# A change to a kernel

A Trainium2 kernel in raw Bass. Each change is traced through the code before it is run; then its result is given, and at the end why.

## The inputs

From the reference program:

~~~python
D_MODEL = 1024
BATCH = 1
SEQ = 256
DEPTH = 2
DEC_BATCH = 8
DEC_SEQ = 1
PAST_LEN = 2048
PAGE_SIZE = 128
N_AB_LAYERS = (DEPTH + 1) // 2
N_C_LAYERS = DEPTH // 2
CHUNK = 64
GLA_HEADS = 4
GLA_DK = D_MODEL // 2 // GLA_HEADS
GLA_DV = D_MODEL // GLA_HEADS
GLA_KEY = GLA_HEADS * GLA_DK
GLA_VAL = GLA_HEADS * GLA_DV
GLA_RANK = 16
GLA_NORMALIZER = 16.0
SSD_INNER = D_MODEL
SSD_HEADDIM = 64
SSD_HEADS = SSD_INNER // SSD_HEADDIM
SSD_STATE = 128
SSD_GROUPS = 2
SSD_CONV = 4
SSD_CONV_DIM = SSD_INNER + 2 * SSD_GROUPS * SSD_STATE
HG_EXPAND = 128
HG_HEADS = D_MODEL // HG_EXPAND
HG_F = HG_HEADS * HG_EXPAND
HG_I = D_MODEL
HG_DI = HG_I // HG_HEADS
N_EXPERTS = 16
N_GROUPS = 4
EXPERTS_PER_GROUP = N_EXPERTS // N_GROUPS
TOP_K = 2
D_FF_EXPERT = 512
ALPHA = (2 * DEPTH) ** 0.25
BETA = (8 * DEPTH) ** -0.25
EPS = 1e-5
AB_SPLITS = (GLA_KEY, GLA_KEY, GLA_VAL, GLA_VAL, GLA_RANK, SSD_INNER, SSD_CONV_DIM, SSD_HEADS)
AB_IN = sum(AB_SPLITS)
C_IN = sum(C_SPLITS)
~~~

The reference program's inputs, by name, type and shape:

~~~text
x_prompt: float32 [1, 256, 1024]
x_sample: float32 [8, 1, 1024]
state_gla: float32 [1, 8, 4, 128, 256]
state_ssd: float32 [1, 8, 16, 128, 64]
state_conv: float32 [1, 8, 3, 1536]
state_hgrn: float32 [1, 8, 8, 128, 128]
w_in_ab: float32 [1, 1024, 5664]
w_gk2: float32 [1, 16, 512]
b_gk2: float32 [1, 512]
gla_norm_w: float32 [1, 256]
conv_w: float32 [1, 4, 1536]
conv_b: float32 [1, 1536]
dt_bias: float32 [1, 16]
a_log: float32 [1, 16]
d_skip: float32 [1, 16]
ssd_norm_w: float32 [1, 1024]
w_out_ab: float32 [1, 2048, 1024]
w_in_c: float32 [1, 1024, 4096]
lower_bounds: float32 [2, 1024]
hg_norm_w: float32 [1, 128]
w_out_c: float32 [1, 1024, 1024]
router_w: float32 [1024, 16]
router_bias: float32 [16]
w_gate: float32 [2, 16, 1024, 512]
w_up: float32 [2, 16, 1024, 512]
w_down: float32 [2, 16, 512, 1024]
ln1_w: float32 [2, 1024]
ln1_b: float32 [2, 1024]
ln2_w: float32 [2, 1024]
ln2_b: float32 [2, 1024]
~~~

## The kernel

This version passes the check below. Parts that the changes do not touch are left out, as marked.

~~~python
# ... lines 1 to 3 stand in the diff
F32 = mybir.dt.float32
ALU = mybir.AluOpType
ACT = mybir.ActivationFunctionType
AX = mybir.AxisListType.X
P = 128
D = 1024
DC = D // P
NP = 256
NB = 8
T = NP + NB
DEPTH = 2
ALPHA = (2 * DEPTH) ** 0.25
EPS = 1e-5
C = 64
NC = NP // C
CS = 128
NCS = NP // CS
E_N, E_G, E_K, FF = 16, 4, 2, 512
SLOTS = 6
SLOT_W = 4096
HEAD_SCALE = 128 ** -0.5
SSD_HEADS = 16
CAP = 64
PCAP = CAP - NB
PLIM = PCAP
DR = 64
NORM_GLA, NORM_SSD, NORM_HG = 256, 512, 128
BIG = 1.0e30
V_BGK, V_GLAN, V_SSDN, V_LN1W, V_LN1B, V_LN2W, V_LN2B, V_HGN, V_LB = 0, 4, 6, 14, 30, 46, 62, 78, 79
V_N = 95
FORGET0, VAL0, OGATE0 = 8, 16, 24
C_AHEAD = [FORGET0 + h for h in range(8)] + [0, VAL0, 1, VAL0 + 1]
C_LATER = [c for h in (0, 2, 4) for c in (h + 2, VAL0 + h + 2, OGATE0 + h // 2, h + 3, VAL0 + h + 3)]
C_ORDER = C_AHEAD + C_LATER + [OGATE0 + h for h in range(3, 8)]
C_FEED = (2, 2, 1, 2, 2, 1, 2, 2, 0, 2, 2, 2)
C_POINTS = [12] + [(DC * 12 + sum(C_FEED) * h + at) // DC
                   for h in range(8) for at in (sum(C_FEED[:4]), sum(C_FEED[:7]), sum(C_FEED))]
ROUTER_W = 32
VEC_N = V_N + DC * ROUTER_W + E_N + 8
Q0, K0, VV0, G0, Z0, XS0, B0, C0 = 0, 4, 8, 16, 24, 32, 40, 42
AB_CHUNKS = 44
AB_ORDER = [Q0, K0, VV0, VV0 + 1, Q0 + 1, K0 + 1, VV0 + 2, VV0 + 3,
            Q0 + 2, K0 + 2, VV0 + 4, VV0 + 5, B0, C0,
            XS0, Q0 + 3, K0 + 3, VV0 + 6, VV0 + 7, XS0 + 1,
            XS0 + 2, XS0 + 3, B0 + 1, C0 + 1, G0, G0 + 1,
            XS0 + 4, XS0 + 5, G0 + 2, G0 + 3, XS0 + 6, XS0 + 7,
            Z0, Z0 + 1, Z0 + 2, Z0 + 3, G0 + 4, G0 + 5,
            G0 + 6, G0 + 7, Z0 + 4, Z0 + 5, Z0 + 6, Z0 + 7]
AB_AHEAD, AB_GLA, AB_SSD = 6, 8, 32
HEAD_FEED = (4, 4, 4, 5, 4, 4, 4, 4, 4, 4, 4, 3)
# ... lines 54 to 61 stand in the diff
        return 128 * c
    return (3088 + 128 * (c - Z0)) if c < XS0 else 4112 + 128 * (c - XS0)
def trunk_program(nc, ins, outs):
    (x_cols, st_gla, st_ssd, state_conv, st_hgrn, w_ab, w_small, w_gk2, vectors, conv_cols, heads16, w_oab, w_c,
     w_oc, w_gate, w_up, w_down) = ins
    (y_cols, gla_p, ssd_p, conv_rows, hg_p, gla_s, ssd_s, conv_old, hg_s) = outs
    with ExitStack() as ctx:
        def sb(name, shape, dt=F32):
            return ctx.enter_context(nc.sbuf_tensor(name, shape, dt))
        sems = {}
        def sem(name):
            if name not in sems:
                sems[name] = ctx.enter_context(nc.semaphore(name))
            return sems[name]
        bank = [ctx.enter_context(nc.psum_tensor(f"bank{i}", [P, 512], F32)) for i in range(8)]
        ring = sb("ring", [P, SLOTS, SLOT_W])
        xT = sb("xT", [P, DC, T])
        A = sb("A", [P, AB_CHUNKS, T])
        W = sb("W", [P, 10880])
        ident = sb("ident", [P, P])
        ones = sb("ones", [P, P])
        mean_ones = sb("mean_ones", [P, P])
        causal = sb("causal", [P, P])
        restart = sb("restart", [P, NP])
        vecs = sb("vecs", [P, VEC_N])
        cols = vecs[:, 0:V_N]
        router = vecs[:, V_N:V_N + DC * ROUTER_W].rearrange("p (c e) -> p c e", e=ROUTER_W)
        rbias = vecs[:, V_N + DC * ROUTER_W:V_N + DC * ROUTER_W + E_N]
        dskip = vecs[:, V_N + DC * ROUTER_W + E_N:VEC_N]
        small = sb("small", [16, 4])
# ... lines 92 to 124 left out
        def conv_acc(c):
            return A[:, Z0 + 2 + CONV.index(c) % 6, :]
        def gate_tanh(c):
            i = GATED.index(c) % 8
# ... lines 129 to 136 left out
        def chunk_copied(eng, *which):
            eng.wait_ge(sem("in0_copied"), max(AB_ORDER.index(c) for c in which) + 1)
# ... lines 139 to 186 left out
        def normed_chunk(eng, k, c):
            for who, chunk_list in NORM_ADDS.items():
                if c in chunk_list:
                    eng.wait_ge(sem(f"norm_done_{who}"), len(chunk_list) * k + chunk_list.index(c) + 1)
# ... lines 191 to 204 left out
        convout = area(10672, 12, NB + 3)
# ... lines 206 to 208 left out
        def _(sp):
# ... lines 210 to 231 left out
            def fill(n, src):
                if n in EXTRA_FREE:
                    name, value = EXTRA_FREE[n]
                    sp.wait_ge(sem(name), value)
                elif BEFORE[n] >= 0:
                    name, value = last_reader(BEFORE[n])
                    sp.wait_ge(sem(name), value)
                sp.dma_start(place_of(n), src).then_inc(sem(f"slot_filled{PLACE[n]}"), 16)
# ... lines 240 to 272 left out
            for g in range(11):
                fill(AB_IN0 + g, w_ab[g])
                if g == 1:
                    for i in range(2):
                        fill(GLA_ST0 + i, st_gla[i])
                if g == 2:
                    for i in range(2):
                        fill(SSD_ST0 + i, st_ssd[i])
            for g in range(4):
                fill(AB_OUT0 + g, w_oab[g])
            fill_experts(MOE0, 0)
            fill_over(0)
            for g in range(4):
                fill(c_in(g), w_c[g])
            for i in range(2):
                fill(HG_ST0 + i, st_hgrn[i])
            for g in range(4, 8):
                fill(c_in(g), w_c[g])
            for g in range(2):
                fill(C_OUT0 + g, w_oc[g])
# ... lines 293 to 301 left out
        wgk = Aflat[0:16, XS0 * T:XS0 * T + 512]
        lrT = A[0:16, XS0 + 2, :]
# ... lines 304 to 349 left out
        def c_copied(eng, chunk):
            eng.wait_ge(sem("in1_copied"), C_ORDER.index(chunk) + 1)
# ... lines 352 to 389 left out
        def _(pool):
# ... lines 391 to 406 left out
            st.add(pool.affine_select(out=ident[:, :], in_=ident[:, :], compare_op=ALU.not_equal, fill=1.0, base=0,
                                      pattern=[[-1, P]], channel_multiplier=1))
            st.add(pool.affine_select(out=causal[:, :], in_=causal[:, :], compare_op=ALU.is_ge, fill=0.0, base=0,
                                      pattern=[[1, P]], channel_multiplier=-1))
            st.add(pool.affine_select(out=strict[:, :], in_=strict[:, :], compare_op=ALU.is_ge, fill=0.0, base=-1,
# ... lines 412 to 416 left out
            st.add(pool.affine_select(out=four(later), in_=four(later), compare_op=ALU.is_ge, fill=0.0, base=-1,
                                      pattern=[[-1, 4], [1, 4]], channel_multiplier=0))
            st.add(pool.affine_select(out=four(itself), in_=four(itself), compare_op=ALU.not_equal, fill=-BIG, base=0,
# ... lines 420 to 431 left out
            def gate_head_gla(h):
                pool.wait_ge(sem("in0_tanh"), GATED.index(G0 + 2 * h + 1) + 1)
# ... lines 434 to 458 left out
            def gate_z(first, end):
                for c in range(Z0 + first, Z0 + end):
                    pool.wait_ge(sem("in0_tanh"), GATED.index(c) + 1)
                    chunk_copied(pool, c)
                    t, z = gate_tanh(c), A[:, c, :]
                    st.run(pool.tensor_scalar(t, t, 0.5, 0.5, ALU.mult, ALU.add))
                    st.run(pool.tensor_tensor(z, z, t, ALU.mult))
                    pool.sem_inc(sem("z_gated"), 1)
            def decay_ssd(h):
                g, half = h // 2, h % 2
                if h == 0:
                    pool.wait_ge(sem("tm_steps"), 2)
                slot_ready(pool, SSD_ST0 + half)
                for b in range(HALF * half, HALF * (half + 1)):
                    s = ssd_state(g, b)
                    st.add(pool.tensor_tensor(s, s, s_egd[:, b, 8 * g:8 * g + 8].rearrange("p (h o) -> p h o", o=1)
                                              .to_broadcast([P, 8, 64]), ALU.mult))
                st.settle()
            def store_states(n0, heads, dst, name):
                for i in range(2):
                    pool.dma_start(dst[i], place_of(n0 + i)).then_inc(sem(name), 16)
            pool.wait_ge(sem("vectors_loaded"), 32)
            st.run(pool.tensor_scalar(glan_half[:, :], cols[:, V_GLAN:V_GLAN + 2], 0.5, None, ALU.mult))
            pool.dma_start(conv_old, state_conv[0, :, 1:3]).then_inc(sem("conv_stored"), 16)
            for h in range(4):
                decay_ssd(h)
                store_prompt_state(0, h, 256, gla_p)
            gate_head_gla(0)
            prompt_states_stored(4)
            stage_end(pool, 1)
            st.add(pool.memset(s_xdec[:, :], 0.0))
            st.add(pool.memset(s_bmask[:, :, :], 0.0))
            st.settle()
            pool.sem_inc(sem("ssd_rows_cleared"), 1)
            store_states(GLA_ST0, 4, gla_s, "gla_stored")
            gate_head_gla(1)
            pool.dma_start(conv_rows, convout).then_inc(sem("conv_stored"), 16)
            for g in range(2):
                gate_z(4 * g, 4 * g + 4)
                if g == 0:
                    gate_head_gla(2)
                    gate_head_gla(3)
                pool.wait_ge(sem("ssd_prompt_state"), g + 1)
                pool.dma_start(ssd_p[g], s_S[:, 1, :]).then_inc(sem("ssd_p_stored"), 16)
            pool.wait_ge(sem("ssd_state_used"), 2)
            store_states(SSD_ST0, 16, ssd_s, "ssd_stored")
            pool.wait_ge(sem("ssd_p_stored"), 32)
            pool.wait_ge(sem("conv_stored"), 32)
            def expert_start(layer):
                for e in range(4):
                    st.add(pool.tensor_copy(xg[:, e, :, PCAP:CAP], xT[:, :, NP:T]))
                st.settle()
                pool.sem_inc(sem("decode_inputs"), 1)
            def norm_adds(k, bcol):
                for i, c in enumerate(NORM_ADDS["pool"]):
                    pool.wait_ge(sem("norm_scaled"), DC * k + c + 1)
                    pool.tensor_scalar(xT[:, c, :], xT[:, c, :], cols[:, bcol + c:bcol + c + 1], None, ALU.add
                                       ).then_inc(sem("norm_done_pool"), 1)
                pool.wait_ge(sem("norm_done_pool"), k + 1)
            stage_end(pool, 2)
            norm_adds(0, V_LN1B)
            stage_end(pool, 3)
            expert_start(0)
            norm_adds(1, V_LN2B)
            stage_end(pool, 4)
            for h in range(8):
                store_prompt_state(1, h, 128, hg_p)
                if h in (2, 4, 6):
                    gate_head_hg(h // 2 - 1)
            for h in range(3, 8):
                gate_head_hg(h)
            prompt_states_stored(12)
            pool.wait_ge(sem("heads_reads_ready"), 12)
            store_states(HG_ST0, 8, hg_s, "hg_stored")
# ... lines 533 to 541 left out
        def _(pe):
# ... lines 543 to 578 left out
            def gated_heads(layer, nh, dv, qa, ka, va, v_ready, between, fill, tail=lambda: None):
                H0, J = 4 * layer, dv // P
# ... lines 581 to 583 left out
                def turn_v(h):
                    n = H0 + h
# ... lines 586 to 593 left out
                def scores(h):
                    hb, n = head_area(h), H0 + h
# ... lines 596 to 608 left out
                def update(h):
                    hb = head_area(h)
                    pe.wait_ge(sem("heads_kv_copied"), 3 * (H0 + h) + 3)
# ... lines 612 to 624 left out
                def outputs(h):
                    hb, n = head_area(h), H0 + h
# ... lines 627 to 630 left out
                    for i in range(2):
# ... lines 632 to 641 left out
                        if i == 1:
                            mm.then_inc(sem("heads_out_ready"), 1)
                        else:
                            fill(h, 8)
                    pe.wait_ge(sem("heads_queries"), n + 1)
                    pe.wait_ge(sem("heads_dec_updated"), F0 + F * (h + 1))
                    if h + 1 < nh:
# ... lines 649 to 656 left out
                def turn_out(h):
                    n = H0 + h
# ... lines 659 to 673 left out
                scores(0)
                update(0)
                for h in range(nh):
                    decode(h, 0)
                    fill(h, 0)
                    if h + 1 < nh:
                        turn_v(h + 1)
                    fill(h, 1)
                    decode(h, 1)
                    fill(h, 2)
                    if h >= 1:
                        turn_out(h - 1)
                    fill(h, 3)
                    if h + 1 < nh:
                        scores(h + 1)
                    fill(h, 4)
                    decode(h, 2)
                    fill(h, 5)
                    fill(h, 6)
                    decode(h, 3)
                    fill(h, 7)
                    outputs(h)
                    fill(h, 9)
                    if h + 1 < nh:
                        update(h + 1)
                    fill(h, 10)
                    fill(h, 11)
                tail()
                turn_out(nh - 1)
# ... lines 703 to 726 left out
            for g in range(2):
                BT, CT = A[:, B0 + g, :], A[:, C0 + g, :]
                pe.wait_ge(sem("conv_silu"), max(CONV.index(c) for c in (B0 + g, C0 + g, XS0 + 4 * g + 3)) + 1)
# ... lines 730 to 735 left out
                for c in range(NCS):
                    s = slice(c * CS, (c + 1) * CS)
                    for j in range(4):
                        pe.transpose(bank[1 + c][:, j * P:(j + 1) * P], A[:, XS0 + 4 * g + j, s], ident[:, :])
                for j in range(4):
                    pe.transpose(bank[3][0:NB, j * P:(j + 1) * P], A[:, XS0 + 4 * g + j, NP:T], ident[:, :])
# ... lines 742 to 825 left out
            def out_part(m, part):
                slot_ready(pe, AB_OUT0 + m // 2)
                w = slot(AB_OUT0 + m // 2, 16)
                for c in part:
                    src = A[:, (VV0 + c) if c < 8 else (XS0 + c - 8), :]
# ... lines 831 to 1090 left out
        def _(act):
# ... lines 1092 to 1100 left out
                hb, n = head_area(h), 4 * layer + h
                act.wait_ge(sem("heads_g_scanned"), n + 1)
                st.add(act.activation(hb["E2"], hb["E1"], ACT.Exp, scale=-1.0))
                st.add(act.activation(hb["EG"], hb["G"], ACT.Exp))
                st.add(act.activation(hb["EL"], hb["EL"], ACT.Exp))
                st.settle()
                act.activation(hb["E1"], hb["E1"], ACT.Exp).then_inc(sem("heads_exps"), 1)
                act.wait_ge(sem("heads_exps"), n + 1)
            def small_exp():
                act.wait_ge(sem("small_loaded"), 48)
                act.activation(small[:, 2:3], small[:, 1:2], ACT.Exp).then_inc(sem("a_exp"), 1)
            def bound_tanh():
                act.wait_ge(sem("lb_steps"), 2)
                act.activation(lbc[:, 0, :], lbc[:, 2, :], ACT.Tanh, scale=0.5).then_inc(sem("lb_steps"), 1)
            def gate_logs(out, z, n):
                act.wait_ge(sem("gkz_ready"), n)
                st.run(act.activation(out, z, ACT.Abs))
                st.run(act.activation(out, out, ACT.Exp, scale=-1.0))
                act.activation(out, out, ACT.Ln, bias=1.0).then_inc(sem("gates_ln"), 1)
            def dt_exp():
                act.wait_ge(sem("dt_steps"), 1)
                act.activation(dtT[:, 2, :], dtT[:, 1, :], ACT.Exp).then_inc(sem("dt_steps"), 1)
            def take_ab(m):
                c = AB_ORDER[m]
                act.wait_ge(sem("in0_ready"), m + 1)
                if c in GATED:
                    i = GATED.index(c)
                    if i >= 12:
                        act.wait_ge(sem("z_gated"), i - 11)
                    elif i >= 8:
# ... lines 1131 to 1151 stand in the diff
            gate_logs(gka[:, :, :], gkz[:, :, :], 1)
            take_ab(1)
            gate_logs(dtT[:, 1, :], dtT[:, 0, :], 1)
            take_ab(2)
            dt_exp()
            take_ab(3)
            exps(0, 0)
            take_ab(4)
            take_ab(5)
            bound_tanh()
            def gated_heads(layer, nh, dv, between, fill, late_fill):
                H0, J = 4 * layer, dv // P
                per = 512 // dv
                def copy_v(h):
                    hb = head_area(h)
                    act.wait_ge(sem("heads_v_turned"), (H0 + h) + 1)
                    for i in range(NC // per):
                        act.copy(hb["vtm"][0:C, per * i:per * (i + 1), 0:dv],
                                 bank[i][0:C, :].rearrange("p (c v) -> p c v", v=dv)).then_inc(sem("heads_kv_copied"), 1)
                    if per == NC:
                        act.sem_inc(sem("heads_kv_copied"), 1)
                def copy_k(h):
                    hb = head_area(h)
                    act.wait_ge(sem("heads_k_turned"), (H0 + h) + 1)
                    act.copy(hb["ktm"][0:C, :, :], bank[3][0:C, :].rearrange("p (c k) -> p c k", k=P)).then_inc(
                        sem("heads_kv_copied"), 1)
                def squares(h):
                    n = H0 + h
                    act.wait_ge(sem("heads_out_ready"), n + 1)
                    act.activation(HSQ[:, 0:2 * dv], bank[5][:, 0:2 * dv], ACT.Square, scale=dv ** -0.5).then_inc(
# ... lines 1182 to 1185 left out
                def roots(h):
                    n = H0 + h
# ... lines 1188 to 1191 left out
                def place_out(h):
                    o0 = VV0 + 2 * h if layer == 0 else 16 + h
                    act.wait_ge(sem("heads_out_turned"), H0 + h + 1)
# ... lines 1195 to 1205 left out
                st.run(act.activation(decx[:, 0:nh, :], (gkg[:, 0:4, NP:T] if layer == 0 else A[:, 8:16, NP:T]), ACT.Exp))
# ... lines 1207 to 1210 left out
                for h in range(nh):
                    if h + 1 < nh:
                        copy_v(h + 1)
                    fill(h, 0)
                    if h >= 1:
                        place_out(h - 1)
                    if h + 1 < nh:
                        copy_k(h + 1)
                    fill(h, 1)
                    if h + 2 < nh:
                        exps(layer, h + 2)
                    if h + 1 < nh:
                        decay_states(h + 1)
                    late = late_fill(h)
                    next(late)
                    squares(h)
                    next(late)
                    roots(h)
                    next(late)
                place_out(nh - 1)
                act.wait_ge(sem("heads_out_placed"), H0 + nh)
            def copy_decays():
                act.wait_ge(sem("tm_steps"), 1)
                t = bank[6]
                st.add(act.copy(s_tm[:, :, :], t[:, 0:64].rearrange("p (a h) -> p a h", h=16)))
                st.add(act.copy(s_dd[0:NB, :], t[0:NB, 64:80]))
                st.add(act.copy(s_el[:, :, :], t[:, 80:112].rearrange("p (a h) -> p a h", h=16)))
                st.add(act.copy(s_egd[:, :, :], t[:, 112:240].rearrange("p (a h) -> p a h", h=16)))
                st.settle()
                act.sem_inc(sem("tm_steps"), 1)
# ... lines 1241 to 1247 stand in the diff
            st.add(act.activation(s_el[:, :, :], s_el[:, :, :], ACT.Exp))
            st.settle()
            act.sem_inc(sem("w_steps"), 1)
            for g in range(2):
                act.wait_ge(sem("ssd_turned"), g + 1)
                st.add(act.copy(s_bdec[0:NB, :], bank[7][0:NB, 0:P]))
                st.add(act.copy(s_btm[:, :, :], bank[4][:, 256:512].rearrange("p (c k) -> p c k", k=P)))
                st.settle()
# ... lines 1256 to 1263 stand in the diff
                        e = s_E[:, c, 2 * pr:2 * pr + 2, :]
                        st.add(act.activation(e, e, ACT.Exp))
                    if pr in (0, 2):
# ... lines 1267 to 1272 stand in the diff
                st.run(act.copy(s_S[:, 0, :], bank[7][:, :]))
                act.sem_inc(sem("ssd_state0"), 1)
                act.wait_ge(sem("eg_steps"), 2 * g + 1)
                st.run(act.copy(s_eg[:, :], bank[5][:, :]))
                act.sem_inc(sem("eg_steps"), 1)
                for i in range(2):
                    act.wait_ge(sem("ssd_reads_ready"), 2 * g + i + 1)
                    act.copy(s_read[:, i, :], bank[5 + 2 * i][:, :]).then_inc(sem("ssd_reads_copied"), 1)
                    if i == 0:
                        take_ab(m0 + 5)
                act.wait_ge(sem("ssd_gated"), g + 1)
                st.run(act.activation(s_sq[:, :, :], A[:, XS0 + 4 * g:XS0 + 4 * g + 4, :], ACT.Square,
                                      scale=NORM_SSD ** -0.5))
                act.sem_inc(sem("ssd_squared"), 1)
            act.wait_ge(sem("ssd_normed"), 2)
            st.run(act.activation(gkg[:, 0:2, :], gkg[:, 0:2, :], ACT.Ln))
            st.run(act.activation(gkg[:, 0:2, :], gkg[:, 0:2, :], ACT.Exp, scale=-0.5))
            act.sem_inc(sem("ssd_roots"), 1)
            stage_end(act, 2)
            def norm_part(k, bcol, after):
                act.preload_act_table_set("natural_log_exp_and_others")
                for c in range(DC):
                    act.wait_ge(sem("norm_centered"), DC * k + c + 1)
                    act.activation(lnsq[:, c, :], xT[:, c, :], ACT.Square, scale=D ** -0.5).then_inc(
                        sem("norm_squares"), 1)
                act.wait_ge(sem("norm_sum"), 2 * k + 2)
                st.run(act.activation(lnr[:, :], bank[7][:, 0:T], ACT.Ln, bias=eps_col[:, :]))
                act.activation(lnr[:, :], lnr[:, :], ACT.Exp, scale=-0.5).then_inc(sem("norm_roots"), 1)
                for c in NORM_ADDS["act"]:
# ... lines 1302 to 1376 left out
            def take_c(m):
                c = C_ORDER[m]
                func, scale = ((ACT.Silu, 1.0), (ACT.Tanh, 0.5), (ACT.Copy, 1.0), (ACT.Silu, 1.0))[c // 8]
# ... lines 1380 to 1384 left out
            def late_c(h):
                yield
                fill_c(h, 2)
                yield
                yield
# ... lines 1390 to 1403 left out
        def _(dve):
            st = Steps(dve, "dve_steps")
            def tt(out, a, b, op):
                st.run(dve.tensor_tensor(out, a, b, op))
            dve.wait_ge(sem("small_ready"), 2)
            dve.tensor_reduce(quarter[:, :], ident[:, :].rearrange("p (q e) -> p e q", q=4)[:, 0:E_N, :], AX, ALU.add
                              ).then_inc(sem("lb_steps"), 1)
            dve.tensor_copy(lrT[:, :], bank[5][0:16, 0:T]).then_inc(sem("small_copied"), 1)
            dve.tensor_scalar(dtT[:, 0, :], bank[6][0:16, 0:T], small[:, 0:1], None, ALU.add).then_inc(sem("small_copied"), 1)
            dve.wait_ge(sem("vectors_loaded"), 32)
            dve.tensor_tensor(lbc[:, 2, :], cols[:, V_LB + 8:V_LB + 16], cols[:, V_LB:V_LB + 8], ALU.subtract
                              ).then_inc(sem("lb_steps"), 1)
            st.add(dve.tensor_scalar(convc[:, :, 24:29], convc[:, :, 24:29], 0.5, None, ALU.mult))
            for h in range(4):
                dve.wait_ge(sem("gk_ready"), h + 1)
                st.add(dve.tensor_scalar(gkz[:, h, :], bank[h][:, 0:T], cols[:, V_BGK + h:V_BGK + h + 1], None, ALU.add))
            st.settle()
            dve.wait_ge(sem("small_copied"), 2)
            dve.sem_inc(sem("gkz_ready"), 1)
            dve.wait_ge(sem("a_exp"), 1)
            st.run(dve.tensor_scalar(small[:, 2:3], small[:, 2:3], -1.0, None, ALU.mult))
            dve.wait_ge(sem("gates_ln"), 1)
            st.run(dve.tensor_scalar(gkz[:, :, :], gkz[:, :, :], 0.0, 1.0 / 16.0, ALU.min, ALU.mult))
            st.run(dve.scalar_tensor_tensor(gkg[:, :, :], gka[:, :, :], -1.0 / 16.0, gkz[:, :, :], ALU.mult, ALU.add))
            dve.wait_ge(sem("gates_ln"), 2)
            st.run(dve.scalar_tensor_tensor(dtT[:, 0, :], dtT[:, 0, :], 0.0, dtT[:, 1, :], ALU.max, ALU.add))
            st.run(dve.tensor_scalar(dtT[:, 2, :], dtT[:, 0, :], small[:, 2:3], None, ALU.mult))
            for c in range(NCS):
                s = slice(c * CS, (c + 1) * CS)
                st.add(dve.tensor_tensor_scan(dtT[:, 1, s], ones[0:16, 0:CS], dtT[:, 2, s], 0.0, ALU.mult, ALU.add))
# ... lines 1434 to 1446 stand in the diff
                                                    acc[:, sh:NP], ALU.mult, ALU.add))
                    st.add(dve.scalar_tensor_tensor(acc[:, NP:T], old, cc[:, 24 + k:25 + k], acc[:, NP:T],
# ... lines 1449 to 1468 stand in the diff
                H0, J = 4 * layer, dv // P
                per = 512 // dv
                F = NB // per
                F0 = 16 * layer
                v4 = lambda t: t.rearrange("p (c t) -> p c t", t=C)
                def prep(h):
                    hb = head_area(h)
                    st.run(dve.tensor_tensor_scan(hb["G"], restart[:, :], ga(h)[:, 0:NP], 0.0, ALU.mult, ALU.add))
                    G4 = v4(hb["G"])
                    st.add(dve.tensor_tensor(v4(hb["E1"]), G4, G4[:, :, C // 2 - 1:C // 2].to_broadcast([P, NC, C]),
                                             ALU.subtract))
                    st.add(dve.tensor_tensor(v4(hb["EL"]), G4[:, :, C - 1:C].to_broadcast([P, NC, C]), G4, ALU.subtract))
                    st.settle()
                    dve.sem_inc(sem("heads_g_scanned"), 1)
                def prods(h):
                    hb = head_area(h)
                    dve.wait_ge(sem("heads_exps"), (H0 + h) + 1)
                    q_ready(h)
                    q, k = qa(h), ka(h)
                    st.add(dve.scalar_tensor_tensor(hb["E1"], q[:, 0:NP], scale, hb["E1"], ALU.mult, ALU.mult))
                    st.add(dve.tensor_tensor(hb["E2"], k[:, 0:NP], hb["E2"], ALU.mult))
                    st.add(dve.tensor_tensor(hb["EL"], k[:, 0:NP], hb["EL"], ALU.mult))
                    st.add(dve.scalar_tensor_tensor(hb["QD"], q[:, 0:NP], scale, hb["EG"], ALU.mult, ALU.mult))
                    st.settle()
                    dve.sem_inc(sem("heads_prepared"), 1)
                def queries(h):
                    st.run(dve.tensor_scalar(QS[:, h % 2, :], qa(h)[:, NP:T], scale, None, ALU.mult))
                    dve.sem_inc(sem("heads_queries"), 1)
                def mask(h):
                    dve.wait_ge(sem("heads_scores_ready"), (H0 + h) + 1)
# ... lines 1499 to 1502 left out
                def states(h):
                    hb, n = head_area(h), H0 + h
# ... lines 1505 to 1515 left out
                def decode(h, q):
                    if q == 0:
                        dve.wait_ge(sem("heads_decayed"), H0 + h + 1)
# ... lines 1519 to 1523 left out
                                                          ALU.mult, ALU.add)
                        up.then_inc(sem("heads_dec_updated"), 1)
                def sums(h):
                    n = H0 + h
                    for i, squares in enumerate((HSQ, READ)):
                        dve.wait_ge(sem("heads_squared"), 2 * n + i + 1)
                        red = dve.tensor_reduce(hms[:, h % 2, 2 * i:2 * i + 2],
                                                squares[:, 0:2 * dv].rearrange("p (i v) -> p i v", v=dv), AX, ALU.add)
                        st.add(red)
                    st.settle()
                    dve.sem_inc(sem("heads_sums"), 1)
                def scaled(h):
                    dve.wait_ge(sem("heads_roots"), H0 + h + 1)
                    for i in range(2):
                        st.add(dve.tensor_scalar(READ[:, i * dv:(i + 1) * dv], bank[3][:, i * dv:(i + 1) * dv],
                                                 hms[:, h % 2, 2 + i:3 + i], None, ALU.mult))
                    for i in range(2):
                        st.add(dve.tensor_scalar(tokens(layer, dv)[:, i, :], bank[5][:, i * dv:(i + 1) * dv],
                                                 hms[:, h % 2, i:i + 1], None, ALU.mult))
                    st.settle()
                    dve.sem_inc(sem("heads_scaled"), 1)
                def place_reads(h):
                    dve.wait_ge(sem("heads_reads_turned"), H0 + h + 1)
                    dve.tensor_copy(oa(h)[:, :, NP:T], read_turned(layer, J).rearrange("p (j b) -> p j b", j=J)).then_inc(
                        sem("heads_reads_placed"), 1)
                prep(0)
                prep(1)
                prods(0)
                mask(0)
                queries(0)
# ... lines 1554 to 1565 stand in the diff
                    if h + 1 < nh:
# ... lines 1567 to 1581 stand in the diff
                        lambda h: A[:, VV0 + 2 * h:VV0 + 2 * h + 2, :], HEAD_SCALE,
                        lambda h: chunk_copied(dve, Q0 + h, K0 + h), fill_ab)
            stage_end(dve, 1)
            st.run(dve.tensor_tensor(s_w[:, :, :], s_el[:, :, :], s_tm[:, 0:2, :], ALU.subtract))
            dve.sem_inc(sem("w_steps"), 1)
            dve.wait_ge(sem("w_steps"), 2)
            st.run(dve.tensor_tensor(s_w[:, :, :], s_w[:, :, :], s_tm[:, 2:4, :], ALU.mult))
            for g in range(2):
                hs = slice(8 * g, 8 * g + 8)
                def per_head(a, n, w=64):
                    return a.rearrange("p (h o) -> p h o", o=1).to_broadcast([n, 8, w])
                h8 = lambda t: t.rearrange("p (h v) -> p h v", h=8)
                dve.wait_ge(sem("ssd_turned"), g + 1)
                for c in range(NCS):
                    xp = h8(bank[1 + c][:, :])
                    st.add(dve.tensor_tensor(h8(s_xdt[:, c, :]), xp, per_head(s_tm[:, 2 + c, hs], P), ALU.mult))
                    st.add(dve.tensor_tensor(h8(s_xw[:, c, :]), xp, per_head(s_w[:, c, hs], P), ALU.mult))
                dve.wait_ge(sem("ssd_rows_cleared"), 1)
                st.add(dve.tensor_tensor(h8(s_xdec[0:NB, :]), h8(bank[3][0:NB, :]), per_head(s_dd[0:NB, hs], NB), ALU.mult))
                dve.wait_ge(sem("ssd_btm_copied"), g + 1)
                st.add(dve.tensor_tensor(s_g0[:, :, :], bank[4][:, 0:256].rearrange("p (c t) -> p c t", t=P),
                                         causal[:, :].rearrange("p (o t) -> p o t", o=1).to_broadcast([P, NCS, P]), ALU.mult))
                st.add(dve.tensor_tensor(
                    s_bmask[0:NB, :, :], s_bdec[0:NB, :].rearrange("p (o k) -> p o k", o=1).to_broadcast([NB, NB, P]),
                    ident[0:NB, 0:NB].rearrange("p (b o) -> p b o", o=1).to_broadcast([NB, NB, P]), ALU.mult))
                st.settle()
                dve.sem_inc(sem("ssd_tm_copied"), 1)
                def sums_read(of):
                    dve.wait_ge(sem("ssd_square_sums"), of + 1)
                    st.run(dve.tensor_scalar(gkg[:, of, :], bank[3][:, 0:T], EPS, None, ALU.add))
                    dve.sem_inc(sem("ssd_normed"), 1)
                def distances(pr):
                    dve.wait_ge(sem("gbc_ready"), 4 * g + pr + 1)
                    for i in range(2):
                        for c in range(NCS):
                            hh = 2 * pr + i
                            st.add(dve.tensor_scalar(s_E[:, c, hh, :], spread_bank(pr)[:, i * NP + c * CS:i * NP + (c + 1) * CS],
# ... lines 1619 to 1629 stand in the diff
                decode_states(0)
# ... lines 1631 to 1638 stand in the diff
                for c in range(NCS):
                    st.run(dve.tensor_tensor(s_E[:, c, :, :], s_E[:, c, :, :],
                                             s_g0[:, c, :].rearrange("p (o t) -> p o t", o=1).to_broadcast([P, 8, P]), ALU.mult))
                    dve.sem_inc(sem("ssd_scores"), 1)
                dve.wait_ge(sem("ssd_state0"), g + 1)
                if g == 1:
                    dve.wait_ge(sem("ssd_p_stored"), 16)
                st.run(dve.tensor_tensor(h8(s_S[:, 1, :]), h8(s_S[:, 0, :]), per_head(s_el[:, 1, hs], P), ALU.mult))
                dve.wait_ge(sem("ssd_update_ready"), 2 * g + 2)
                st.run(dve.tensor_tensor(s_S[:, 1, :], s_S[:, 1, :], bank[7][:, :], ALU.add))
                dve.sem_inc(sem("ssd_prompt_state"), 1)
                dve.wait_ge(sem("eg_steps"), 2 * g + 2)
                dve.wait_ge(sem("ssd_inter"), g + 1)
                st.run(dve.tensor_tensor(s_yi[:, :], s_eg[:, :], bank[3][:, :], ALU.mult))
                for j in range(4):
                    y = A[:, XS0 + 4 * g + j, :]
                    st.add(dve.scalar_tensor_tensor(y[:, 0:NP], y[:, 0:NP], dskip[:, 4 * g + j:4 * g + j + 1],
                                                    bank[1 + j // 2][:, (j % 2) * NP:(j % 2 + 1) * NP], ALU.mult, ALU.add))
                dve.wait_ge(sem("ssd_state_used"), g + 1)
                for j in range(4):
                    y = A[:, XS0 + 4 * g + j, :]
                    st.add(dve.scalar_tensor_tensor(y[:, NP:T], y[:, NP:T], dskip[:, 4 * g + j:4 * g + j + 1],
                                                    bank[4][:, 256 + j * NB:256 + (j + 1) * NB], ALU.mult, ALU.add))
                st.settle()
                dve.sem_inc(sem("ssd_outputs_read"), 1)
                ys = A[:, XS0 + 4 * g:XS0 + 4 * g + 4, :]
                st.run(dve.tensor_tensor(ys[:, :, CS:NP], ys[:, :, CS:NP], s_yi[:, :].rearrange("p (j t) -> p j t", t=P), ALU.add))
                dve.wait_ge(sem("z_gated"), 4 * g + 4)
                st.run(dve.tensor_tensor(ys, ys, A[:, Z0 + 4 * g:Z0 + 4 * g + 4, :], ALU.mult))
                dve.sem_inc(sem("ssd_gated"), 1)
            sums_read(1)
            dve.wait_ge(sem("ssd_roots"), 1)
            for j in range(8):
                w = cols[:, V_SSDN + j:V_SSDN + j + 1]
                dve.scalar_tensor_tensor(A[:, XS0 + j, :], A[:, XS0 + j, :], w, gkg[:, j // 4, :], ALU.mult, ALU.mult
# ... lines 1674 to 1885 left out
_OUTS = {"y": (128, 8, 264), "gla_p": (1, 1, 4, 128, 256), "ssd_p": (2, 128, 512), "conv_rows": (128, 12, 11),
         "hg_p": (1, 1, 8, 128, 128), "gla_s": (2, 128, 4096), "ssd_s": (2, 128, 4096), "conv_old": (8, 2, 1536),
         "hg_s": (2, 128, 4096)}
def kernel(**inputs):
    import numpy as np
    import concourse.bacc as bacc
    from concourse.bass_utils import run_bass_kernel_spmd
# ... lines 1893 to 1898 left out
    def rows_of(state):
        _, b, h, k, w = state.shape
# ... lines 1901 to 1908 left out
    conv = np.concatenate([v["state_conv"][0].reshape(24, -1), v["conv_w"][0], v["conv_b"]], axis=0)
    laid = {
# ... lines 1911 to 1922 left out
        "conv_cols": conv.reshape(29, 12, P).transpose(2, 1, 0),
# ... lines 1924 to 1941 left out
    conv = o["conv_rows"].transpose(2, 1, 0).reshape(NB + 3, 12 * P)
    ssd_p = o["ssd_p"].reshape(2, P, 8, 64).transpose(0, 2, 1, 3).reshape(1, 1, SSD_HEADS, P, 64)
    conv_s = np.concatenate([o["conv_old"], conv[3:, None, :]], axis=1)[None]
    return (y[None, :NP], y[NP:, None], o["gla_p"], ssd_p, conv[None, None, :3], o["hg_p"],
            states_of(o["gla_s"], NB, 4, 256), states_of(o["ssd_s"], NB, SSD_HEADS, 64), conv_s,
            states_of(o["hg_s"], NB, 8, 128))
~~~

## The check

Each version is built for the chip and then run in the instruction-level simulator with its race detector on. The run must end, and the outputs must be finite and agree with the reference within bounds. A version can fail by a data race, a semaphore race, a deadlock, NaN or inf, wrong values, a read of memory that it has not written, or a refusal by the build. The simulator fills memory that was never written with NaN and refuses most reads of bytes that still belong to an earlier tile. The race detector takes semaphore waits and drains, with what follows from them, as order. Queue order serves between TensorE's matmuls and transposes, except in the row-tile case below; on another engine it does not order a compute instruction's write after an earlier compute instruction's read, whatever the distance. It also counts as data races, when nothing orders them, two engines on one PSUM bank and 32-partition quadrant, reads included; two matmuls from different row tiles of one tiling mode into one bank and quadrant; and two Pool instructions in which different Q7 cores both read or both write the same 16 partitions, the cores being counted from each operand's start partition. A wait on an engine's compute instruction covers its earlier compute instructions. Most reads of SBUF or PSUM bytes last written under another tensor's name are refused, padding included.

## Change 1, to the kernel above

~~~diff
--- before.py
+++ after.py
@@ -1,3 +1,4 @@
+import itertools
 from contextlib import ExitStack
 import concourse.bass as bass
 from concourse import mybir
@@ -54,8 +55,11 @@
 HEAD_POINTS = (sum(HEAD_FEED[:4]), sum(HEAD_FEED[:7]), sum(HEAD_FEED))
 AB_POINTS = [AB_GLA] + [(DC * AB_GLA + HEAD_POINTS[2] * h + at) // DC for h in range(4) for at in HEAD_POINTS]
 GLA_FILLS = [AB_ORDER[AB_POINTS[k]:AB_POINTS[k + 1]] for k in range(12)]
-CONV_FILLS = [[c for c in fills if c >= XS0] for fills in GLA_FILLS]
-CONV = [c for fills in CONV_FILLS for c in fills]
+CONV = [c for fills in GLA_FILLS for c in fills if c >= XS0]
+CONV_AT = {(1, "first"): [0], (1, "scores"): [1], (1, "late"): [2], (2, "first"): [3], (2, "scores"): [4], (2, "late"): [5],
+           (2, "end"): [6], (3, "first"): [7], (3, "scores"): [8], (3, "late"): [9]}
+TANH_AT = {(1, 1): [0], (1, 2): [1, 2], (2, 1): [3], (2, 2): [4, 5], (3, 0): [6], (3, 1): [7], (3, 2): [8, 9]}
+SILU_AT = {(2, "first"): [0, 1], (2, "scores"): [2], (2, "end"): [3], (3, "first"): [4, 5], (3, "late"): [6, 7]}
 GATED = [c for c in AB_ORDER if G0 <= c < XS0]
 def ab_col(c):
     if c < Z0:
@@ -1131,21 +1135,19 @@
                         act.wait_ge(sem("heads_gated"), (i - 8) // 2 + 1)
                     act.activation(gate_tanh(c), ab_bank(m)[:, 0:T], ACT.Tanh, scale=0.5).then_inc(sem("in0_tanh"), 1)
                 act.copy(A[:, c, :], ab_bank(m)[:, 0:T]).then_inc(sem("in0_copied"), 1)
-            def conv_tanh(point):
-                for c in CONV_FILLS[point]:
-                    i = CONV.index(c)
+            def conv_tanh(which):
+                for i in which:
                     act.wait_ge(sem("conv_done"), i + 1)
-                    act.activation(A[:, c, :], conv_acc(c), ACT.Tanh).then_inc(sem("conv_tanh"), 1)
+                    act.activation(A[:, CONV[i], :], conv_acc(CONV[i]), ACT.Tanh).then_inc(sem("conv_tanh"), 1)
             def fill_ab(h, i):
                 for m in range(AB_POINTS[3 * h + i], AB_POINTS[3 * h + i + 1]):
                     take_ab(m)
-                if 3 * h + i >= 2:
-                    conv_tanh(3 * h + i - 2)
+                conv_tanh(TANH_AT.get((h, i), []))
             def late_ab(h):
                 for m in range(AB_POINTS[3 * h + 2], AB_POINTS[3 * h + 3]):
                     take_ab(m)
                     if m == AB_POINTS[3 * h + 3] - 1:
-                        conv_tanh(3 * h)
+                        conv_tanh(TANH_AT.get((h, 2), []))
                     yield
             small_exp()
             take_ab(0)
@@ -1241,7 +1243,6 @@
                 take_ab(6)
                 take_ab(7)
             gated_heads(0, 4, 256, copy_decays, fill_ab, late_ab)
-            conv_tanh(10)
             stage_end(act, 1)
             act.wait_ge(sem("w_steps"), 1)
             st.add(act.activation(s_w[:, :, :], s_w[:, :, :], ACT.Exp))
@@ -1256,8 +1257,6 @@
                 act.sem_inc(sem("ssd_btm_copied"), 1)
                 m0 = AB_SSD + 6 * g
                 take_ab(m0)
-                if g == 0:
-                    conv_tanh(11)
                 for pr in range(4):
                     act.wait_ge(sem("ssd_diffs"), 4 * g + pr + 1)
                     for c in range(NCS):
@@ -1267,6 +1266,8 @@
                         take_ab(m0 + 1 + pr // 2)
                 st.settle()
                 act.sem_inc(sem("ssd_exps"), 1)
+                if g == 0:
+                    conv_tanh([10, 11])
                 take_ab(m0 + 3)
                 take_ab(m0 + 4)
                 act.wait_ge(sem("ssd_update_ready"), 2 * g + 1)
@@ -1434,13 +1435,16 @@
             st.add(dve.tensor_copy(dtT[:, 1, NP:T], dtT[:, 2, NP:T]))
             st.settle()
             dve.sem_inc(sem("dt_steps"), 1)
-            def conv(c):
+            def conv_steps(i):
+                c = CONV[i]
                 j = c - XS0
                 x, acc, cc = A[:, c, :], conv_acc(c), convc[:, j, :]
                 chunk_copied(dve, c)
                 st.add(dve.tensor_copy(convout[:, j, :], x[:, NP - 3:T]))
                 st.run(dve.tensor_scalar(acc, x, cc[:, 27:28], cc[:, 28:29], ALU.mult, ALU.add))
                 for k in range(3):
+                    if k == 1:
+                        yield
                     sh = 3 - k
                     old = cc[:, 0:24].rearrange("p (b j) -> p b j", j=3)[:, :, k]
                     st.add(dve.scalar_tensor_tensor(acc[:, sh:NP], x[:, 0:NP - sh], cc[:, 24 + k:25 + k],
@@ -1449,20 +1453,19 @@
                                                     ALU.mult, ALU.add))
                     st.settle()
                 dve.sem_inc(sem("conv_done"), 1)
-            def conv_silu(c):
-                dve.wait_ge(sem("conv_tanh"), CONV.index(c) + 1)
+                yield
+            def conv_silu(i):
+                c = CONV[i]
+                dve.wait_ge(sem("conv_tanh"), i + 1)
                 st.run(dve.scalar_tensor_tensor(A[:, c, :], A[:, c, :], 1.0, conv_acc(c), ALU.add, ALU.mult))
                 dve.sem_inc(sem("conv_silu"), 1)
-            def convs(point):
-                if 0 <= point - 3 < len(CONV_FILLS):
-                    for c in CONV_FILLS[point - 3]:
-                        conv_silu(c)
-                if 0 <= point - 1 < len(CONV_FILLS):
-                    for c in CONV_FILLS[point - 1]:
-                        conv(c)
-            def fill_ab(h, i):
-                convs(3 * h + i)
-                if 3 * h + i == 1:
+            def fill_ab(h, point):
+                for i in SILU_AT.get((h, point), []):
+                    conv_silu(i)
+                for i in CONV_AT.get((h, point), []):
+                    for _ in conv_steps(i):
+                        pass
+                if (h, point) == (0, "late"):
                     dve.wait_ge(sem("lb_steps"), 3)
                     st.run(dve.tensor_scalar(lbc[:, 1, :], lbc[:, 0, :], -0.25, 0.25, ALU.mult, ALU.add))
             def gated_heads(layer, nh, dv, qa, ka, ga, oa, scale, q_ready, fill):
@@ -1554,12 +1557,13 @@
                 states(0)
                 for h in range(nh):
                     decode(h, 0)
-                    if h + 1 < nh:
-                        prods(h + 1)
+                    if h == 0:
+                        prods(1)
+                    fill(h, "first")
                     decode(h, 1)
                     if h >= 1:
                         place_reads(h - 1)
-                    fill(h, 0)
+                    fill(h, "scores")
                     if h + 1 < nh:
                         mask(h + 1)
                     decode(h, 2)
@@ -1567,15 +1571,16 @@
                         queries(h + 1)
                     if h + 2 < nh:
                         prep(h + 2)
-                    fill(h, 1)
+                    fill(h, "late")
                     decode(h, 3)
+                    if h + 2 < nh:
+                        dve.wait_ge(sem("heads_out_ready"), H0 + h + 1)
+                        prods(h + 2)
                     sums(h)
                     if h + 1 < nh:
                         states(h + 1)
                     scaled(h)
-                    fill(h, 2)
-                if layer == 0:
-                    convs(3 * nh)
+                    fill(h, "end")
                 place_reads(nh - 1)
                 dve.wait_ge(sem("heads_reads_placed"), H0 + nh)
             gated_heads(0, 4, 256, lambda h: A[:, Q0 + h, :], lambda h: A[:, K0 + h, :], lambda h: gkg[:, h, :],
@@ -1619,11 +1624,16 @@
                                                      s_tm[:, c, 8 * g + hh:8 * g + hh + 1], 0.0, ALU.subtract, ALU.min))
                     st.settle()
                     dve.sem_inc(sem("ssd_diffs"), 1)
+                steps = itertools.chain(conv_steps(10), conv_steps(11)) if g == 0 else iter(())
                 def decode_states(b0):
                     for b in range(b0, b0 + 4):
                         dve.wait_ge(sem("ssd_dec_ready"), NB * g + b + 1)
                         s = ssd_state(g, b)
                         dve.tensor_tensor(s, s, h8(bank[7 - 2 * (b % 2)][:, :]), ALU.add).then_inc(sem("ssd_dec_updated"), 1)
+                        if b != 3:
+                            next(steps, None)
+                        if g == 0 and b in (5, 6):
+                            conv_silu(b + 3)
                 distances(0)
                 distances(1)
                 distances(2)
@@ -1631,8 +1641,8 @@
                 distances(3)
                 decode_states(4)
                 if g == 0:
-                    convs(13)
-                    convs(14)
+                    conv_silu(10)
+                    conv_silu(11)
                 else:
                     sums_read(0)
                 dve.wait_ge(sem("ssd_exps"), g + 1)
~~~

### Trace

1. Hunks in order.
 - Import of itertools.
 - `CONV_FILLS` goes; `CONV` has conv indices 0 to 11, `CONV_AT` and `TANH_AT` name 0 to 9, and `SILU_AT` names 0 to 7.
 - ACT: `conv_tanh(which)` takes index lists; its calls move, with [10, 11] now after `ssd_exps` in g=0. Semaphores `conv_done`, `conv_tanh`.
 - DVE: `conv` becomes the generator `conv_steps(i)`, writing `convout` and `conv_acc`; `conv_silu(i)`; `fill_ab` takes a point name.
 - DVE `gated_heads`: `prods(h + 2)` moves to iteration h behind a wait on `heads_out_ready`; the trailing `convs(3 * nh)` goes.
 - DVE SSD part: convs 10 and 11 are stepped inside `decode_states`; silus 8 to 11 follow there.

2. Which chunks are they? `HEAD_POINTS` is (17, 29, 48), so `AB_POINTS` is [8,10,11,14,16,17,20,22,23,26,28,29,32]. `AB_ORDER[8:32]` filtered by `c >= XS0` gives CONV = B0, C0, XS0, XS0+1, XS0+2, XS0+3, B0+1, C0+1, XS0+4, XS0+5, XS0+6, XS0+7. That is twelve entries, the same as before. Their copy positions are 12, 13, 14, 19, 20, 21, 22, 23, 26, 27, 30, 31.

3. Is each accumulator slot free when reused? `conv_acc` uses chunk Z0+2+i%6. Conv 6 at (2,"end") reuses slot 0, and silu 0 ran at (2,"first"). Conv 8 at (3,"scores") follows silu 2 at (2,"scores"). Conv 9 at (3,"late") follows silu 3 at (2,"end"). Convs 10 and 11 follow silus 4 and 5 at (3,"first"). Each silu is an `st.run` behind its `conv_tanh` wait, so ACT's read of the slot is also over. ACT's later copies into the same chunks are m=34 (Z0+2, slot 0), issued after `ssd_diffs` 3, and m=35 (slot 1); silus 6 and 7 ran at (3,"late"). In g=1, m=40 comes after `ssd_diffs` 7, behind silus 8 and 9. Slots are ordered.

4. Do the conv and tanh waits form a cycle? First trip: conv 0 at (1,"first") wants `in0_copied` 13, given by ACT's second late step of head 0. Tanh 0 at ACT (1,1) wants `conv_done` 1, which that conv gives. Middle: tanhs 1 and 2 come after `roots(1)`, with conv 2 at (1,"late") before `sums(1)`; silus 0 and 1 at (2,"first") then want `conv_tanh` 2, which is due by then. Conv 4 at (2,"scores") wants position 20, taken in ACT `fill(2,0)`. Last: tanh 6 at (3,0) needs conv 6 at (2,"end"); tanh 7 at (3,1) needs conv 7 at (3,"first"); tanhs 8 and 9 follow `roots(3)`, and conv 9 precedes `sums(3)`. No cycle shows in the printed order.

5. Does `prods(h + 2)` overwrite operands still in use? It writes E1, E2, EL and QD. PE `outputs(h)` raises `heads_out_ready` on its i==1 matmul, and DVE waits for H0+h+1. The Trainium skill states that MATMULs complete in program order, so the i==0 reads are covered too. Can the inputs arrive? For layer 0, `prods(3)` at h=1 needs position 16, taken in ACT `fill(1,1)`, before `squares(1)`. For layer 1, chunk 2 at C position 12 falls in the (0,1) interval 12 to 13, and chunk 7 at position 25 falls in (5,1), 25 to 26; `fill_c` itself is not printed.

6. Did PE lean on the old place of `heads_prepared`? It once implied `scaled` and `states` of an earlier head. Now `turn_out(h)` stands before `scores(h + 2)` on PE, and it transposes results of `scaled(h)`, which follows `states(h + 1)` on DVE. Its wait lines are left out; nothing printed contradicts them. `head_area` is left out as well.

7. Does the generator finish? Each `conv_steps` yields twice. In `decode_states`, `next` runs at b=0, 1, 2, 4, 5, 6, 7. Conv 10 does its first part at b=0 and finishes at b=1; conv 11 starts at b=2 and finishes at b=4. `conv_done` reaches 12 at b=4. ACT asks for 11 and 12 after four `ssd_diffs` waits, and `distances(3)` precedes b=4. Silus 10 and 11 follow b=7. `st` is settled at each yield. PE's g=0 wait on `conv_silu` is max(0,1,5)+1 = 6, met in head 3; its g=1 wait is 12, met after b=7. Counts agree.

8. What else reads what convs 10 and 11 write? Their first instruction is `st.add(dve.tensor_copy(convout[:, j, :], x[:, NP - 3:T]))`, with j = c - XS0, so j = 6 for i=10 and j = 7 for i=11. The reader is on Pool: `pool.dma_start(conv_rows, convout)`, which moves all twelve rows. Formerly `convs(3 * nh)` with nh=4 ran point 12, i.e. `CONV_FILLS[11]` = XS0+6 and XS0+7, inside `gated_heads`, before `stage_end(dve, 1)`. So every `convout` row preceded the stage end.

9. Does the Pool path still order them? Its printed sequence is `stage_end(pool, 1)`, two memsets, `pool.sem_inc(sem("ssd_rows_cleared"), 1)`, `store_states(GLA_ST0, ...)`, `gate_head_gla(1)`, then the `conv_rows` DMA. Nothing here waits on `conv_done`, and no line is left out between `gate_head_gla(1)` and the DMA. `gate_head_gla(1)` starts with `in0_tanh` for G0+3, position 29, taken by ACT in head 3, before stage 1 ends. Its unprinted tail serves GLA head 1, whose results precede stage 1's end as well.

10. Where are the DVE writes now? After `stage_end(dve, 1)`: row 6 in `decode_states(0)` at b=0, and row 7 at b=2, after `distances(0)` to `distances(2)`. DVE waits for `ssd_rows_cleared` earlier, but Pool raises that before issuing the DMA, so it orders neither direction. The later Pool waits on `ssd_prompt_state` come after the DMA. A DMA read of `convout[:, 6:8, :]` and a DVE write of the same SBUF bytes therefore have no edge between them. In that window the DMA may also carry unwritten bytes into `conv_rows`, a secondary symptom that depends on timing.

11. Remaining place: ACT blocks on `conv_done` 12 before `take_ab(35)`. PE's interleaving there is left out, so a stall cannot be shown; `in0_copied` stands at 35 by then.

12. Weighing: the unordered `convout` accesses exist on every schedule, because the stage end that separated them now lies before the writes. NaN in `conv_rows` is only possible, when the DMA wins. A deadlock finds no support. The forecast is a data race on `convout` between Pool's `conv_rows` DMA and DVE's convs 10 and 11.

Verdict before the run: it fails with a data race (chance of passing: 6 in 100).

### Result

The version read memory that it had not written, or went out of bounds.

~~~text
RuntimeError: Attempt to read data for sbuf tensor W (id: 9) accessed memory that's partially uninitialized
~~~

## Trying a fix

Steps 8 to 10 found it: the tensor `W` (id 9) likely holds `convout`, and Pool's `conv_rows` DMA reads rows 6 and 7 unwritten. The DMA must follow `conv_done` 12; placed after Pool's first `ssd_prompt_state` wait, it delays no gate.

~~~diff
--- before.py
+++ after.py
@@ -497,5 +497,4 @@
             store_states(GLA_ST0, 4, gla_s, "gla_stored")
             gate_head_gla(1)
-            pool.dma_start(conv_rows, convout).then_inc(sem("conv_stored"), 16)
             for g in range(2):
                 gate_z(4 * g, 4 * g + 4)
@@ -505,4 +504,7 @@
                 pool.wait_ge(sem("ssd_prompt_state"), g + 1)
                 pool.dma_start(ssd_p[g], s_S[:, 1, :]).then_inc(sem("ssd_p_stored"), 16)
+                if g == 0:
+                    pool.wait_ge(sem("conv_done"), 12)
+                    pool.dma_start(conv_rows, convout).then_inc(sem("conv_stored"), 16)
             pool.wait_ge(sem("ssd_state_used"), 2)
             store_states(SSD_ST0, 16, ssd_s, "ssd_stored")
~~~

DVE raises `conv_done` to 12 before its first `ssd_prompt_state`, so the new wait adds no deadlock and orders all twelve rows before the DMA. Pool still waits for `conv_stored` 32 before `stage_end(pool, 2)`, and the total is unchanged. The risk left is the unprinted place of `convc`, which convs 10 and 11 now read after stage 1: were it shared with the SSD areas, a second fault could show. A pass is likely. Chance of passing: 85 in 100.

The patched version passed the check.

The pass confirms that the `conv_rows` DMA was the refused read, and that `convc`, whose place is left out, brought no second fault; the patched version was not run on a chip. The body of `area`, which places `convout`, is left out, so that `convout` lies in `W` rests on the message and on this pass. The patch cures the fault and keeps all of the change. It gives up issuing that DMA before Pool's first `gate_z`. The explicit `conv_done` wait is already implied by `ssd_prompt_state` 1.

## Why change 1 failed

The deciding rule is the check's: no read of unwritten bytes. Before the change, `convs(3 * nh)` put the last row copies ahead of `stage_end(dve, 1)`, and `stage_end(pool, 1)` stood ahead of the DMA. A chip raises no such error, but nothing in the failing code orders the DMA after DVE's copies of rows 6 and 7, so `conv_rows` could carry leftover bytes in two rows: real harm, not run.

The trace in hindsight. Steps 8 to 10 found the cause. Step 12 ranked its symptoms wrongly, with "NaN in `conv_rows` is only possible, when the DMA wins" and a data race put first. It never weighed how late the writes sit against how early the DMA is issued.

The printed code shows the distance. After the stage end Pool has two memsets, the issue of stores and one gate head. DVE must first receive `ssd_rows_cleared`, which Pool raises before the DMA, then `ssd_btm_copied`, three `distances` calls and `ssd_dec_ready` before row 6, and row 7 comes two updates later. The DMA was thus very likely to read first, and the simulator refuses such a read. Step 10 called this read "a secondary symptom", though it was the one reported. The missing order it named is real, and the patched version supplies it: both `ssd_prompt_state` 1 and `conv_done` 12 precede the DMA. Recounted, the chunk positions in step 2 and the generator steps in step 7 hold.

To carry over. When producer instructions move past a stage end, list every reader on another engine or in a DMA that relied on it for any of the bytes they write. If such a reader is issued well before the moved writes, and nothing has written those bytes earlier, forecast the uninitialized read ahead of the race.
